# A change to a kernel

A Trainium2 kernel in raw Bass. Each change is traced through the code before it is run; then its result is given, and at the end why.

## The inputs

From the reference program:

~~~python
D_MODEL = 1024
BATCH = 1
SEQ = 2048
DEPTH = 1
D_MIX = D_MODEL
D_HYENA = D_MIX // 2
D_POOL = D_MIX - D_HYENA
HYENA_ORDER = 2
SHORT_CONV = 3
FILTER_EMB = 33
FILTER_HIDDEN = 64
FILTER_INNER = 2
DECAY_TARGET = 1e-2
FAST_DECAY_PCT = 0.3
SLOW_DECAY_PCT = 1.5
POOL_WINDOWS = (2, 4, 8, 16)
N_POOL_GROUPS = len(POOL_WINDOWS)
POOL_GROUP = D_POOL // N_POOL_GROUPS
D_HY_STREAMS = (HYENA_ORDER + 1) * D_HYENA
D_IN_PROJ = D_HY_STREAMS + D_HYENA + 2 * D_POOL
DEEPNORM_ALPHA = (2.0 * DEPTH) ** 0.25
DEEPNORM_BETA = (8.0 * DEPTH) ** -0.25
LN_EPS = 1e-5
kernel_name = "hybrid_hyena_pool_adaln_deepnorm_encoder"
_drawn_inputs = setup_inputs
def setup_inputs(seed: int = 0) -> dict:
    key = jax.random.key(seed)
    ks = jax.random.split(key, 21)
    f32 = jnp.float32
    def nrm(k, shape, scale):
        return jax.random.normal(k, shape, f32) * scale
    n = DEPTH
    return {
        "x": nrm(ks[0], (BATCH, SEQ, D_MODEL), 1.0),
        "c": nrm(ks[1], (BATCH, D_MODEL), 1.0),
        "w_ada": nrm(ks[2], (n, D_MODEL, 3 * D_MODEL), 0.5 * D_MODEL ** -0.5),
        "b_ada": nrm(ks[3], (n, 3 * D_MODEL), 0.02),
        "w_in": nrm(ks[4], (n, D_MODEL, D_IN_PROJ), D_MODEL ** -0.5),
        "b_in": nrm(ks[5], (n, D_IN_PROJ), 0.02),
        "conv_w": nrm(ks[6], (n, SHORT_CONV, D_HY_STREAMS), SHORT_CONV ** -0.5),
        "conv_b": nrm(ks[7], (n, D_HY_STREAMS), 0.02),
        "filt_w1": nrm(ks[8], (n, FILTER_EMB, FILTER_HIDDEN), FILTER_EMB ** -0.5),
        "filt_b1": nrm(ks[9], (n, FILTER_HIDDEN), 0.1),
        "filt_w_inner": nrm(ks[10], (n, FILTER_INNER, FILTER_HIDDEN, FILTER_HIDDEN), FILTER_HIDDEN ** -0.5),
        "filt_b_inner": nrm(ks[11], (n, FILTER_INNER, FILTER_HIDDEN), 0.1),
        "filt_w_out": nrm(ks[12], (n, FILTER_HIDDEN, HYENA_ORDER * 2 * D_HYENA),
                          FILTER_HIDDEN ** -0.5 * (SEQ / 8.0) ** -0.5),
        "filt_freq": 1.0 + nrm(ks[13], (n, FILTER_HIDDEN), 0.1),
        "hyena_bias": nrm(ks[14], (n, HYENA_ORDER, D_HYENA), 1.0),
        "pool_w": nrm(ks[15], (n, N_POOL_GROUPS, POOL_GROUP, POOL_GROUP), POOL_GROUP ** -0.5),
        "pool_scale": 1.0 + nrm(ks[16], (n, D_POOL), 0.1),
        "w_out": nrm(ks[17], (n, D_MIX, D_MODEL), D_MIX ** -0.5 * DEEPNORM_BETA),
        "b_out": nrm(ks[18], (n, D_MODEL), 0.02),
        "ln_g": 1.0 + nrm(ks[19], (n, D_MODEL), 0.05),
        "ln_b": nrm(ks[20], (n, D_MODEL), 0.02),
    }
def setup_inputs(seed=0):
    import zlib
    import numpy as np
    out = dict(_drawn_inputs(seed))
    spreads = {}
    factors = {'b_in': 3.832, 'pool_scale': 8.0, 'b_out': 8.0, 'ln_b': 2.95}
    for name, (base, spread) in spreads.items():
        noise = np.random.default_rng([zlib.crc32(name.encode()), seed]).standard_normal(out[name].shape)
        drawn = base * np.exp(spread * noise) if base else spread * noise
        out[name] = jnp.asarray(drawn.astype(out[name].dtype))
    for name, factor in factors.items():
        out[name] = (out[name] * factor).astype(out[name].dtype)
    return out
~~~

## The kernel

This version passes the check below. Parts that the changes do not touch are left out, as marked.

~~~python
from contextlib import ExitStack
import math
import numpy as np
import concourse.bass as bass
from concourse import mybir
F32 = mybir.dt.float32
F32R = mybir.dt.float32r
ALU = mybir.AluOpType
ACT = mybir.ActivationFunctionType
P = 128
D = 1024
L = 2048
DH = 512
NF = 2 * L
KT = D // P
PROJ = 3 * DH + DH + 2 * DH
EMB, HID = 33, 64
GS = L // P
GF = NF // P
NU = 16
CH = 512
# ... lines 22 to 25 left out
PAD = 8
# ... lines 27 to 30 left out
def _hilo(a, axis):
    hi = _round12(a)
    lo = _round12(np.asarray(a, np.float64) - hi)
    return np.ascontiguousarray(np.stack([hi, lo], axis=axis))
def shape_tables():
# ... lines 36 to 47 left out
    w1s = _hilo(parts[0], 2)
    w1f = _hilo(np.stack(parts, 2), 3)
# ... lines 50 to 53 left out
    iw1 = _hilo(back, 3)
# ... lines 55 to 57 left out
    gen = np.block([[c, -s], [s, c]])
# ... lines 59 to 61 left out
    first = np.zeros((P, P))
    first[0:64, 0:32], first[0:64, 64:96] = np.cos(a0), -np.sin(a0)
    first[0:64, 64] = 1.0 - 2.0 * (n % 2)
    first[64:128, 32:64], first[64:128, 96:128] = np.cos(a32), -np.sin(a32)
    first_inv = first.T.copy()
    first_inv[0] *= 0.5
    first_inv[64] *= 0.5
    at_row = np.array([64 * i + 32 * (t2 // 16 % 2) + 16 * (t2 // 32) + t2 % 16 for i in range(2) for t2 in range(64)])
    side_by_side = np.array([2 * r + i for i in range(2) for r in range(64)])
    def of_filter(a):
        out = np.zeros_like(a)
# ... lines 73 to 88 stand in the diff
    bands = (EMB - 1) // 2
    w = f32(2.0 * math.pi / L) * np.arange(L, dtype=f32)[:, None]
    f = np.linspace(1e-4, bands - 1, bands, dtype=f32)[None, :]
    fw = (f * w).astype(np.float64)
    z = np.concatenate([t, np.cos(fw), -np.sin(fw)], axis=-1).astype(f32)
# ... lines 94 to 97 left out
    z2 = np.concatenate([grouped(z).reshape(L, EMB).T, grouped(z[::-1]).reshape(L, EMB).T], 0)
    dec = np.stack([grouped(dec), grouped(dec[::-1])], 2)
    edge = np.ones((4, 2, PAD))
    for gi, win in enumerate(WINDOWS):
        h = win // 2
        for i in range(h):
            edge[gi, 0, i] = win / (i + h)
        for i in range(h - 1):
            edge[gi, 1, PAD - 1 - i] = win / (1 + i + h)
# ... lines 107 to 114 stand in the diff
def laid_out(given):
    return {"t_xt": np.ascontiguousarray(given["x"][0].T),
            "t_win": np.ascontiguousarray(given["w_in"][0].reshape(KT, P, PROJ // P, P).transpose(2, 1, 0, 3))}
def mm3(nc, out, w, m, start, stop):
    nc.tensor.matmul(out, w[0], m[0], start=start, stop=False, skip_group_check=True)
    nc.tensor.matmul(out, w[0], m[1], start=False, stop=False, skip_group_check=True)
    return nc.tensor.matmul(out, w[1], m[0], start=False, stop=stop, skip_group_check=True)
def f32(ap):
    return ap.bitcast(F32)
def plain(eng, sem, value):
    eng.wait_ge(sem, value)
def after(eng, sem, count):
    if not (isinstance(count, int) and count <= 0):
        eng.wait_ge(sem, count)
U = 4
# ... lines 130 to 132 left out
def pipeline(eng, units, steps, peel=(0,)):
    bodies = units // U
    steps = [step if len(step) == 3 else (*step, 2) for step in steps]
    first = max(1, *(-(-(lag + start) // U) for _, lag, start in steps))
# ... lines 137 to 153 left out
class Scope:
# ... lines 155 to 163 left out
    def sb(self, name, shape, dt=F32):
        return self.ctx.enter_context(self.nc.sbuf_tensor(f"{self.tag}_{name}", shape, dt))
    def ps(self, name, shape):
        return self.ctx.enter_context(self.nc.psum_tensor(f"{self.tag}_{name}", shape, F32))
    def sem(self, name):
        self.semaphores.append(self.nc.alloc_semaphore(f"{self.tag}_{name}"))
        return self.semaphores[-1]
    def sems(self, name, n=2):
        return [self.sem(f"{name}{i}") for i in range(n)]
    def block(self):
        return self.ctx.enter_context(self.nc.Block())
def front(nc, t, hfil, wfil, tabs, scale1, shift, rows):
# ... lines 176 to 180 left out
    with Scope(nc, "net") as s:
# ... lines 182 to 200 left out
        zeroed, loaded, step, split_hi, split_lo, copied = (
            s.sem(n) for n in ("zeroed", "loaded", "step", "split_hi", "split_lo", "copied"))
        lin_done, arg_done, turn_done, fold_done, sin_done = (
            s.sems(n) for n in ("lin_done", "arg_done", "turn_done", "fold_done", "sin_done"))
        w_in, g_in = s.sems("w_in", KT), s.sems("g_in")
        wraw_in, whi_done, wlo_done = (s.sem(n) for n in ("wraw_in", "whi_done", "wlo_done"))
        c_loaded, b_loaded, silu_done, acc_done, sum_done, cols_done, gate_done, prod_done, rows_out = (
            s.sem(n) for n in ("c_loaded", "b_loaded", "silu_done", "acc_done", "sum_done", "cols_done",
# ... lines 209 to 212 left out
        def _(sp):
            sp.dma_start(feat[0:2 * EMB, :], t["t_z"][:, :]).then_inc(loaded, 16)
            with nc.allow_non_contiguous_dma(reason="columns of small vectors"):
                for half in range(2):
                    hs = slice(64 * half, 64 * half + 64)
                    for c, src in ((0, t["filt_b1"]), (3, t["filt_freq"])):
                        sp.dma_start(cols[hs, c:c + 1], src.rearrange("o p -> p o")).then_inc(loaded, 16)
                    sp.dma_start(cols[hs, 1:3], t["filt_b_inner"][0, :, :].rearrange("i p -> p i")).then_inc(loaded, 16)
            sp.wait_ge(zeroed, 1)
            for half in range(2):
                hs = slice(64 * half, 64 * half + 64)
# ... lines 224 to 230 left out
            wsrc = t["w_ada"][0, :, :].rearrange("(k p) n -> p k n", p=P)
            for q in range(2):
                cols_q = slice(2 * D + q * CH, 2 * D + (q + 1) * CH)
                sp.dma_start(wa[:, :, cols_q], wsrc[:, :, cols_q]).then_inc(g_in[q], 16)
            with nc.allow_non_contiguous_dma(reason="columns of small vectors"):
# ... lines 236 to 248 stand in the diff
            pool.wait_ge(zeroed, 1)
            nc.gpsimd.memset(ones[:, :], 1.0).then_inc(zeroed, 1)
            pool.wait_ge(whi_done, 1)
            nc.gpsimd.tensor_tensor(wfil[:, 1, :, :], wraw[:, :, :], f32(wfil[:, 0, :, :]),
                                    ALU.subtract).then_inc(wlo_done, 1)
            pool.wait_ge(wlo_done, 1)
        @block.tensor
        def _(pe):
            def layer_product(layer):
                src, k = (feat, 2 * EMB) if layer == 0 else (h[:, :, :].rearrange("p a b -> p (a b)"), P)
                for a in range(2):
                    if layer:
                        pe.wait_ge(sin_done[a], layer)
                    for c in range(2 * a, 2 * a + 2):
                        mm = nc.tensor.matmul(ps[:, c, :], wl[0:k, layer, :], src[0:k, c * CH:(c + 1) * CH],
                                              start=True, stop=True)
                    mm.then_inc(lin_done[a], 1)
            def gate_product(q):
                pe.wait_ge(g_in[q], 16)
                for k in range(KT):
                    mm = nc.tensor.matmul(ps_gate[0:1, q, :], c_silu[:, k:k + 1],
                                          wa[:, k, 2 * D + q * CH:2 * D + (q + 1) * CH], start=k == 0, stop=k == KT - 1)
                mm.then_inc(sum_done, 1)
# ... lines 272 to 280 left out
            for j in range(16):
                mm = nc.tensor.matmul(ps_cols[:, j:j + 1], acc[:, j * P:(j + 1) * P], ones[:, :], start=True, stop=True,
                                      skip_group_check=True)
            mm.then_inc(sum_done, 1)
        @block.vector
        def _(dve):
            def weigh(k):
                dve.wait_ge(w_in[k], 16)
                if k == 0:
                    dve.wait_ge(silu_done, 1)
                    nc.vector.tensor_scalar(acc[:, :], wa[:, 0, 0:2 * D], c_silu[:, 0:1], None,
                                            ALU.mult).then_inc(acc_done, 1)
                else:
                    dve.wait_ge(acc_done, k)
                    nc.vector.scalar_tensor_tensor(out=acc[:, :], in0=wa[:, k, 0:2 * D], scalar=c_silu[:, k:k + 1],
                                                   in1=acc[:, :], op0=ALU.mult, op1=ALU.add).then_inc(acc_done, 1)
            n = 0
            for layer in range(3):
                for a in range(2):
# ... lines 300 to 302 left out
                    nc.vector.tensor_scalar(arg[:, a, :], psf[:, a, :], cols[:, layer:layer + 1], cols[:, 3:4],
                                            ALU.add, ALU.mult).then_inc(arg_done[a], 1)
                weigh(3 * layer)
                for a in range(2):
                    dve.wait_ge(turn_done[a], 2 * layer + 2)
                    for c in (C1, C2):
                        nc.vector.scalar_tensor_tensor(out=arg[:, a, :], in0=turn[:, a, :], scalar=-c,
                                                       in1=arg[:, a, :], op0=ALU.mult, op1=ALU.add).then_inc(step, 1)
# ... lines 311 to 356 left out
        for step, lag in steps:
# ... lines 358 to 363 left out
def filter_stage1(nc, t, tabs, hfil, wfil, kseq):
    with Scope(nc, "fs1") as s:
        e0 = s.sb("e0", [1, P])
        bias = s.sb("bias", [1, 2, DH])
        tab = [s.sb(f"tab{b}", [P, 2, 2, P], F32R) for b in range(3)]
        dec = [s.sb(f"dec{b}", [P, 2, DH]) for b in range(3)]
        kf = [s.sb(f"k{b}", [P, 2, DH]) for b in range(3)]
# ... lines 371 to 379 left out
        stored = s.sems("stored", 4)
        block = s.block()
        N = 2 * GS
        @block.sync
        def _(sp):
# ... lines 385 to 394 left out
            def store(n):
                sp.wait_ge(evac_done[n % 2], n // 2 + 1)
                sp.dma_start(group_rows(kseq[n % 2], n // 2), xo[n % 4][:, :, :]).then_inc(stored[n % 4], 16)
# ... lines 398 to 408 left out
        def _(pe):
            def gen(n):
# ... lines 411 to 413 left out
                for part, (a, b) in enumerate(((0, 0), (0, 1), (1, 0))):
                    for h in range(2):
                        hs = slice(64 * h, 64 * h + 64)
                        mm = nc.tensor.matmul(gen_ps[r][:, h, :], hfil[hs, a, g, :], wfil[hs, b, o, :],
                                              start=part == 0, stop=part == 2 and (g > 0 or h == 1), skip_group_check=True)
                if g == 0:
                    mm = nc.tensor.matmul(gen_ps[r][:, 0, :], e0[:, :], bias[0:1, o, :], start=False, stop=True,
                                          skip_group_check=True)
                mm.then_inc(gen_done[r], 1)
            def stage1(n):
# ... lines 424 to 427 left out
                for h in range(2):
                    for part, (a, m) in enumerate(((0, khi), (0, klo), (1, khi))):
                        for jj in range(2):
                            js = slice(64 * jj, 64 * jj + 64)
                            mm = nc.tensor.matmul(s1_ps[r][:, jj, :], tab[g % 3][js, h, a, :], m[r3][js, h, :],
                                                  start=h == 0 and part == 0, stop=h == 1 and part == 2,
                                                  skip_group_check=True)
# ... lines 435 to 463 left out
            def evac(n):
                act.wait_ge(s1_done[n % 2], n // 2 + 1)
                after(act, stored[n % 4], 16 * (n // 4))
                nc.scalar.activation(xo[n % 4][:, :, :], s1_ps[n % 2][:, :, :], ACT.Copy).then_inc(evac_done[n % 2], 1)
# ... lines 468 to 511 left out
        n, c, b, bank = q // 4, q % 4, q // 4 % 2, q % 2
# ... lines 513 to 535 left out
    def conv(self, dve, n, step, count, done, parts=1):
# ... lines 537 to 539 left out
        rows = [[self.row[:, PAD - 1 + i:PAD - 1 + i + L].rearrange("p (a j g) -> p j a g", j=parts, g=L // 32 // parts)[:, j]
                 for j in range(parts)] for i in range(3)]
# ... lines 542 to 556 left out
        self.nc, self.pj, self.first, self.base = nc, pj, first, base
# ... lines 558 to 571 left out
        j, use = part % 2, 2 * i + part // 2
# ... lines 573 to 576 left out
        src = self.pj.cv[:, 0:L].rearrange("p (q g) -> p g q", g=GS)
# ... lines 578 to 580 left out
    def read(self, act, i, part):
        j, use = part % 2, 2 * i + part // 2
        act.wait_ge(self.tr_done[j], use + 1)
        after(act, self.st_stored[j], 16 * use)
        self.nc.scalar.activation(self.st[j][:, :, :], self.px[j][:, :], ACT.Copy).then_inc(self.tr_read[j], 1)
    def store(self, sp, vx, i, part):
        j, use = part % 2, 2 * i + part // 2
        sp.wait_ge(self.tr_read[j], use + 1)
        col = P * (self.base + i)
        sp.dma_start(vx[:, 4 * part:4 * part + 4, col:col + P], self.st[j][:, :, :]).then_inc(self.st_stored[j], 16)
# ... lines 591 to 595 left out
        self.nc, self.pj, self.first, self.base = nc, pj, first, base
# ... lines 597 to 607 left out
        q, b, use = 4 * (self.first + 2 * i + 1) + c, c % 2, 2 * i + c // 2
# ... lines 609 to 620 left out
    def store(self, sp, g2, i, c):
        b, use = c % 2, 2 * i + c // 2
        sp.wait_ge(self.g2_done[b], use + 1)
        cols = slice(c * CH, (c + 1) * CH)
        sp.dma_start(g2[self.base + i, :, cols], self.pj.cv[:, cols]).then_inc(self.g2_stored, 16)
# ... lines 626 to 630 left out
def values_and_filters(nc, t, tabs, pj, scale1, shift, kseq, kfreq, vx):
    with Scope(nc, "p1") as s:
        tn = Turned(nc, s, pj, 0, 0)
        xt = [s.sb(f"xt{b}", [P, 2, CH]) for b in range(2)]
        xt += [pj.cv[:, 2 * b * CH:2 * (b + 1) * CH].rearrange("p (a c) -> p a c", a=2) for b in range(2)]
        gen = s.sb("gen", [P, 2, P], F32R)
        first = s.sb("first", [P, 2, P], F32R)
        a = [s.sb(f"a{b}", [P, 2, DH]) for b in range(3)]
        ahi = [s.sb(f"ahi{b}", [P, 2, DH], F32R) for b in range(2)]
        alo = [s.sb(f"alo{b}", [P, 2, DH], F32R) for b in range(2)]
        out = [s.sb(f"out{b}", [P, 2, DH]) for b in range(3)]
        ps = [s.ps(f"ps{b}", [P, 2, CH]) for b in range(2)]
        tabs_in, copied = s.sem("tabs_in"), s.sem("copied")
        xt_in, u_done, uhi_done, ulo_done = (s.sems(n, 4) for n in ("xt_in", "u_done", "uhi_done", "ulo_done"))
        a_in, stored = s.sems("a_in", 3), s.sems("stored", 3)
# ... lines 646 to 648 left out
        N = 2 * NU
# ... lines 650 to 652 left out
        turn_at = {step + 1 + part: (i, part) for step, i in conv_at.items() for part in range(4)}
        S = N + 7
# ... lines 655 to 666 left out
            def store(n):
                sp.wait_ge(even_out[n % 2], n // 2 + 1)
                sp.wait_ge(odd_out[n % 2], n // 2 + 1)
                sp.dma_start(pair_rows(kfreq[n // NU], n % NU), out[n % 3][:, :, :]).then_inc(stored[n % 3], 16)
# ... lines 671 to 745 left out
        def _(act):
# ... lines 747 to 755 left out
            def evac(n):
                act.wait_ge(mm_done[n % 2], n // 2 + 1)
                after(act, stored[n % 3], 16 * (n // 3))
                nc.scalar.activation(out[n % 3][:, 0, :], ps[n % 2][:, 0, :], ACT.Copy).then_inc(even_out[n % 2], 1)
# ... lines 760 to 776 left out
        def _(dve):
# ... lines 778 to 797 left out
            def evac(n):
                dve.wait_ge(mm_done[n % 2], n // 2 + 1)
                after(dve, stored[n % 3], 16 * (n // 3))
                nc.vector.tensor_copy(out[n % 3][:, 1, :], ps[n % 2][:, 1, :]).then_inc(odd_out[n % 2], 1)
# ... lines 802 to 816 left out
def signal_stage1(nc, tabs, pj, vx, xseq, g2):
    with Scope(nc, "p2") as s:
# ... lines 819 to 822 left out
        tab = [s.sb(f"tab{b}", [P, 2, P], F32R) for b in range(3)]
        xo = [s.sb(f"xo{b}", [P, 2, DH]) for b in range(3)]
        ps = [s.ps(f"ps{b}", [P, 2, CH]) for b in range(2)]
        z_in, tab_in, stored = (s.sems(n, 3) for n in ("z_in", "tab_in", "stored"))
        hi_done, lo_done, mm_done, out0, out1 = (s.sems(n) for n in ("hi_done", "lo_done", "mm_done", "out0", "out1"))
        block = s.block()
        first = 16
        S = GS + 6
        chunk_at = {2 * c + 1: c for c in range(8)}
        @block.sync
        def _(sp):
# ... lines 834 to 839 left out
            def store(n):
                sp.wait_ge(out0[n % 2], n // 2 + 1)
                sp.wait_ge(out1[n % 2], n // 2 + 1)
                sp.dma_start(group_rows(xseq, n), xo[n % 3][:, :, :]).then_inc(stored[n % 3], 16)
# ... lines 844 to 856 left out
            for b in range(3):
                sp.wait_ge(stored[b], 16 * len(range(b, GS, 3)))
# ... lines 859 to 866 left out
        def _(pe):
            def unit(n):
# ... lines 869 to 873 left out
                for part, (w, m) in enumerate(((0, zhi), (0, zlo), (1, zhi))):
                    for jj in range(2):
                        js = slice(64 * jj, 64 * jj + 64)
                        mm = nc.tensor.matmul(ps[r][:, jj, :], tab[n % 3][js, w, :], m[r][js, :],
                                              start=part == 0, stop=part == 2, skip_group_check=True)
                mm.then_inc(mm_done[r], 1)
# ... lines 880 to 886 left out
        def _(act):
            def high(n):
                act.wait_ge(z_in[n % 3], 16 * (n // 3) + 16)
                after(act, mm_done[n % 2], n // 2)
                nc.scalar.activation(zhi[n % 2][:, :], z[n % 3][:, :], ACT.Copy).then_inc(hi_done[n % 2], 1)
            def evac(n):
                act.wait_ge(mm_done[n % 2], n // 2 + 1)
                after(act, stored[n % 3], 16 * (n // 3))
                nc.scalar.activation(xo[n % 3][:, 0, :], ps[n % 2][:, 0, :], ACT.Copy).then_inc(out0[n % 2], 1)
# ... lines 896 to 907 left out
        def _(dve):
            def low(n):
                dve.wait_ge(hi_done[n % 2], n // 2 + 1)
                after(dve, mm_done[n % 2], n // 2)
                nc.vector.tensor_tensor(zlo[n % 2][:, :], z[n % 3][:, :], f32(zhi[n % 2][:, :]),
                                        ALU.subtract).then_inc(lo_done[n % 2], 1)
            def evac(n):
                dve.wait_ge(mm_done[n % 2], n // 2 + 1)
                after(dve, stored[n % 3], 16 * (n // 3))
                nc.vector.tensor_copy(xo[n % 3][:, 1, :], ps[n % 2][:, 1, :]).then_inc(out1[n % 2], 1)
            for step in range(S):
                if step < GS:
                    low(step)
                if 0 <= step - 2 < GS:
                    evac(step - 2)
                c = due(chunk_at, step - 2)
                if c is not None and c == 3:
                    gt.conv(dve, 0)
                if c is not None and c >= 4:
                    gt.gate(dve, 0, c - 4)
def spectrum_product(nc, tag, tabs, t, pj, xseq, kfreq, bseq, first, vx=None, g2=None):
# ... lines 929 to 952 stand in the diff
        conv_at = {4 * i + 5: i for i in range(4)}
        turn_at = {4 * i + 6 + part // 2: i for i in range(4) for part in (0, 2)}
        @block.sync
        def _(sp):
            def load_a(n):
# ... lines 958 to 989 stand in the diff
                    if step - 2 in turn_at:
                        i = turn_at[step - 2]
                        for part in range(4):
                            if 4 * i + 6 + part // 2 == step - 2:
                                tn.store(sp, vx, i, part)
                if gt and 0 <= step - 3 < 16 and (step - 3) % 8 >= 4:
                    gt.store(sp, g2, (step - 3) // 8, (step - 3) % 4)
            sp.wait_ge(stored, 16 * NU)
            if tn:
                tn.finish(sp, 4)
            if gt:
                gt.finish(sp, 2)
        @block.gpsimd
# ... lines 1003 to 1041 stand in the diff
                    fwd(step)
                if step < 16:
                    pj.half_chunk(pe, q0 + step, 0)
                if 0 <= step - 1 < NU:
                    inv(step - 1)
                if step < 16:
                    pj.half_chunk(pe, q0 + step, 1)
                if tn and step in turn_at:
                    i = turn_at[step]
                    for part in range(4):
                        if 4 * i + 6 + part // 2 == step:
                            tn.turn(pe, i, part)
# ... lines 1054 to 1082 stand in the diff
                        tn.to_row(act, c // 4, c % 4)
                    elif c % 8 < 4:
# ... lines 1085 to 1117 stand in the diff
                if gt and 0 <= c < 16:
                    if c % 8 == 3:
# ... lines 1120 to 1129 stand in the diff
        x = [s.sb(f"x{b}", [P, 2, DH]) for b in range(2)]
        xhi = s.sb("xhi", [P, 2, DH], F32R)
        xlo = s.sb("xlo", [P, 2, DH], F32R)
        x1 = [s.sb(f"x1{b}", [P, DH]) for b in range(2)]
        z = [s.sb(f"z{b}", [P, DH]) for b in range(2)]
# ... lines 1135 to 1141 left out
        xhi_done, xlo_done = s.sem("xhi_done"), s.sem("xlo_done")
        x_in, x1_in, itab_in, ftab_in, inv_done, z_done, zhi_done, zlo_done, fwd_done, out0, out1, stored = (
            s.sems(n) for n in ("x_in", "x1_in", "itab_in", "ftab_in", "inv_done", "z_done", "zhi_done", "zlo_done",
                                "fwd_done", "out0", "out1", "stored"))
        block = s.block()
        q0 = 40
        S = GS + 7
        chunk_at = {2 * c + 1: c for c in range(8)}
        @block.sync
        def _(sp):
            def load_inv(n):
                if n < GS:
# ... lines 1154 to 1157 left out
                    sp.dma_start(f32(itab[r][:, :, :, :]), tabs["iw1"][n, :, :, :, :]).then_inc(itab_in[r], 16)
                    after(sp, z_done[r], n // 2)
                    sp.dma_start(x1[r][:, :], vx[:, n, DH:2 * DH]).then_inc(x1_in[r], 16)
            def load_fwd(n):
                if n < GS:
                    r = n % 2
                    after(sp, fwd_done[r], n // 2)
                    sp.dma_start(f32(ftab[r][:, :, :]), tabs["w1s"][n, :, :, :]).then_inc(ftab_in[r], 16)
            def store(n):
                r, used = n % 2, n // 2
                sp.wait_ge(out0[r], used + 1)
                sp.wait_ge(out1[r], used + 1)
                sp.dma_start(group_rows(xseq, n), xo[r][:, :, :]).then_inc(stored[r], 16)
# ... lines 1171 to 1187 left out
            for b in range(2):
                sp.wait_ge(stored[b], 16 * GS // 2)
            gt.finish(sp, 1)
        @block.gpsimd
        def _(pool):
            def zlow(n):
# ... lines 1194 to 1196 left out
                nc.gpsimd.tensor_tensor(zlo[r][:, :], z[r][:, :], f32(zhi[r][:, :]),
                                        ALU.subtract).then_inc(zlo_done[r], 1)
# ... lines 1199 to 1205 left out
        def _(pe):
            def inv(n):
# ... lines 1208 to 1211 left out
                for m in range(2):
                    mm = mm3(nc, z_ps[r][:, :], (itab[r][:, m, 0, :], itab[r][:, m, 1, :]),
                             (xhi[:, m, :], xlo[:, m, :]), m == 0, m == 1)
                mm.then_inc(inv_done[r], 1)
            def fwd(n):
# ... lines 1217 to 1221 left out
                for part, (w, m) in enumerate(((0, zhi), (0, zlo), (1, zhi))):
                    for jj in range(2):
                        js = slice(64 * jj, 64 * jj + 64)
                        mm = nc.tensor.matmul(s_ps[r][:, jj, :], ftab[r][js, w, :], m[r][js, :],
# ... lines 1226 to 1238 left out
        def _(act):
# ... lines 1240 to 1249 left out
            def evac(n):
                r, used = n % 2, n // 2
                act.wait_ge(fwd_done[r], used + 1)
                after(act, stored[r], 16 * used)
                nc.scalar.activation(xo[r][:, 0, :], s_ps[r][:, 0, :], ACT.Copy).then_inc(out0[r], 1)
# ... lines 1255 to 1268 left out
        def _(dve):
# ... lines 1270 to 1280 left out
            def evac(n):
                r, used = n % 2, n // 2
                dve.wait_ge(fwd_done[r], used + 1)
                after(dve, stored[r], 16 * used)
                nc.vector.tensor_copy(xo[r][:, 1, :], s_ps[r][:, 1, :]).then_inc(out1[r], 1)
# ... lines 1286 to 1422 left out
def last_inverse(nc, t, tabs, bseq, rows, g2, ya, gate_bias, whl):
    with Scope(nc, "fin") as s:
# ... lines 1425 to 1427 left out
        tab = [s.sb(f"tab{b}", [P, 2, 2, P], F32R) for b in range(4)]
# ... lines 1429 to 1437 left out
        hi_done, lo_done, mm_done, y_done, w_in, w_scaled, whi_done, wlo_done = (
            s.sems(n) for n in ("hi_done", "lo_done", "mm_done", "y_done", "w_in", "w_scaled", "whi_done", "wlo_done"))
# ... lines 1440 to 1485 left out
        def _(act):
# ... lines 1487 to 1493 left out
            def evac(n):
                r = n % 2
                act.wait_ge(mm_done[r], n // 2 + 1)
                after(act, tr_done[r], n // 2)
                nc.scalar.activation(z[r][:, :], z_ps[r][:, :], ACT.Copy).then_inc(z_done[r], 1)
# ... lines 1499 to 1534 left out
def output_norm(nc, t, ya, yp, whl, gate_bias, out):
    with Scope(nc, "out") as s:
        yb = s.sb("yb", [P, 4, L])
        yhi = [s.sb(f"yhi{b}", [P, KT, P], F32R) for b in range(2)]
        ylo = [s.sb(f"ylo{b}", [P, KT, P], F32R) for b in range(2)]
# ... lines 1540 to 1551 left out
        x_in, hi_done, lo_done, mm_done, step, skip_done, sum_done, var_done, root_done, norm_done, scaled, o_done, stored = (
# ... lines 1553 to 1556 left out
        def _(sp):
# ... lines 1558 to 1560 left out
            def load(it, b):
# ... lines 1562 to 1564 left out
                src = t["x"][0, row:row + P, :] if isinstance(it, int) else t["x"][0, bass.ds(row, P), :]
# ... lines 1566 to 1571 left out
            def store(it, b):
                r, used = at(it, b, 2)
                sp.wait_ge(o_done[r], used + 1)
                row = P * (U * it + b)
                dst = out[0, row:row + P, :] if isinstance(it, int) else out[0, bass.ds(row, P), :]
                sp.dma_start(dst, o[r][:, :]).then_inc(stored[r], 16)
# ... lines 1578 to 1582 left out
        def _(pe):
            def unit(it, b):
                r, used = at(it, b, 2)
                after(pe, sum_done[r], used)
                for part in range(2):
                    pe.wait_ge(lo_done[r], 2 * used + part + 1)
                    for h in range(2):
                        cols = slice(h * CH, (h + 1) * CH)
                        for k in range(4 * part, 4 * part + 4):
                            mm = mm3(nc, ps[r][:, h, :], (yhi[r][:, k, :], ylo[r][:, k, :]),
# ... lines 1593 to 1614 left out
        def _(pool):
# ... lines 1616 to 1618 left out
            for n in range(GS):
# ... lines 1620 to 1622 left out
                nc.gpsimd.tensor_tensor(o[b][:, :], res[b][:, :], ln_g[:, :], ALU.mult).then_inc(scaled[b], 1)
                pool.wait_ge(scaled[b], it + 1)
                nc.gpsimd.tensor_tensor(o[b][:, :], o[b][:, :], ln_b[:, :], ALU.add).then_inc(o_done[b], 1)
        @block.vector
        def _(dve):
            def low(it, b):
# ... lines 1629 to 1632 left out
                nc.vector.tensor_tensor(ylo[r][:, 0:4, :], ya[:, :, cols],
                                        f32(yhi[r][:, 0:4, :]), ALU.subtract).then_inc(lo_done[r], 1)
                dve.wait_ge(hi_done[r], 2 * used + 2)
                nc.vector.tensor_tensor(ylo[r][:, 4:8, :], yb[:, :, cols],
                                        f32(yhi[r][:, 4:8, :]), ALU.subtract).then_inc(lo_done[r], 1)
            def skip(it, b):
# ... lines 1639 to 1641 left out
                nc.vector.scalar_tensor_tensor(out=res[r][:, :], in0=x[r][:, :], scalar=ALPHA, in1=gate_bias[:, :],
                                               op0=ALU.mult, op1=ALU.add).then_inc(skip_done[r], 1)
            def norm(it, b):
# ... lines 1645 to 1654 left out
                nc.vector.tensor_tensor(res[r][:, :], ps[r][:, :, :].rearrange("p a b -> p (a b)"), res[r][:, :],
                                        ALU.add).then_inc(sum_done[r], 1)
# ... lines 1657 to 1665 left out
                then(nc.vector.tensor_tensor(sm[r][:, 2:3], sm[r][:, 2:3], sm[r][:, 1:2], ALU.mult))
                then(nc.vector.tensor_scalar(sm[r][:, 2:3], sm[r][:, 2:3], -0.5, 1.5, ALU.mult, ALU.add))
                then(nc.vector.tensor_tensor(sm[r][:, 3:4], sm[r][:, 2:3], sm[r][:, 1:2], ALU.mult))
                assert done[0] == STEPS
                nc.vector.tensor_scalar(res[r][:, :], res[r][:, :], mv[r][:, 0:1], sm[r][:, 3:4],
                                        ALU.subtract, ALU.mult).then_inc(norm_done[r], 1)
            pipeline(dve, GS, [(low, 0), (skip, 0), (norm, 1)])
def encoder_layer(nc, t, out):
# ... lines 1674 to 1676 left out
    kfreq = scratch("kfreq", [2, NF, DH])
    xseq = [scratch(f"xseq{o}", [NF, DH]) for o in range(2)]
    bseq = [scratch(f"bseq{o}", [NF, DH]) for o in range(2)]
    vx = scratch("vx", [P, GS, 2 * DH])
    g2 = scratch("g2", [4, P, L])
# ... lines 1682 to 1688 stand in the diff
        with (nc.sbuf_tensor("hfil", [P, 2, GS, P], F32R, side="right") as hfil,
              nc.sbuf_tensor("wfil", [P, 2, 2, DH], F32R, side="right") as wfil):
            front(nc, t, hfil, wfil, tabs, scale1, shift, rows)
            filter_stage1(nc, t, tabs, hfil, wfil, kseq)
        with Scope(nc, "prj") as u:
            pj = Projection(nc, t, u)
            values_and_filters(nc, t, tabs, pj, scale1, shift, kseq, kfreq, vx)
            signal_stage1(nc, tabs, pj, vx, xseq[0], g2)
            spectrum_product(nc, "p3", tabs, t, pj, xseq[0], kfreq[0], bseq[0], 6, vx=vx)
            between_orders(nc, tabs, pj, vx, bseq[0], xseq[1], g2)
            spectrum_product(nc, "p5", tabs, t, pj, xseq[1], kfreq[1], bseq[1], 12, g2=g2)
            pooling(nc, t, pj, yp)
        with (nc.sbuf_tensor("ya", [P, 4, L], F32, side="right") as ya,
              nc.sbuf_tensor("gate_bias", [P, D], F32, side="right") as gate_bias,
              nc.sbuf_tensor("whl", [P, 2, KT, D], F32R, side="right") as whl):
            last_inverse(nc, t, tabs, bseq[1], rows, g2, ya, gate_bias, whl)
# ... lines 1705 to 1723 left out
~~~

## The check

Each version is built for the chip and then run in the instruction-level simulator with its race detector on. The run must end, and the outputs must be finite and agree with the reference within bounds. A version can fail by a data race, a semaphore race, a deadlock, NaN or inf, wrong values, a read of memory that it has not written, or a refusal by the build. The simulator fills memory that was never written with NaN and refuses most reads of bytes that still belong to an earlier tile.

## Change 1, to the kernel above

~~~diff
--- before.py
+++ after.py
@@ -73,16 +73,14 @@
         out[np.ix_(at_row, side_by_side)] = a
         return out
     def forward(mats):
-        out = np.zeros((P, 4, P))
+        out = np.zeros((P, 2, P))
         for i in range(2):
-            for o in range(2):
-                out[at_row, 2 * i + o, 64 * i:64 * i + 64] = mats[i][:, 64 * o:64 * o + 64]
+            out[at_row, i, :] = mats[i]
         return out
     def backward(mats):
         out = np.zeros((P, 2, P))
         for i in range(2):
-            for o in range(2):
-                out[64 * o:64 * o + 64, i, at_row] = mats[o][64 * i:64 * i + 64, :]
+            out[:, i, at_row] = mats[i]
         return out
     f32 = np.float32
     t = np.linspace(0.0, 1.0, L, dtype=f32)[:, None]
@@ -107,8 +105,7 @@
     return {
         "t_w1f": w1f, "t_w1s": w1s, "t_iw1": iw1,
         "t_kgen": _hilo(of_filter(gen), 1), "t_kfirst": _hilo(of_filter(first), 1),
-        "t_f0": _hilo(forward((first, gen)), 2), "t_f1": _hilo(forward((gen, gen)), 2),
-        "t_i0": _hilo(backward((first_inv, gen.T)), 2), "t_i1": _hilo(backward((gen.T, gen.T)), 2),
+        "t_fwd": _hilo(forward((first, gen)), 2), "t_inv": _hilo(backward((first_inv, gen.T)), 2),
         "t_z": np.ascontiguousarray(z2), "t_decay": np.ascontiguousarray(dec),
         "t_edge": np.ascontiguousarray(edge, f32), "t_eye": np.eye(P, dtype=f32),
     }
@@ -236,13 +233,13 @@
                 sp.dma_start(b_cols[:, :], t["b_ada"][0, 0:2 * D].rearrange("(k p) -> p k", p=P)).then_inc(b_loaded, 16)
             sp.dma_start(b_gate[:, :], t["b_ada"][:, 2 * D:3 * D]).then_inc(b_loaded, 16)
             sp.dma_start(b_out[:, :], t["b_out"]).then_inc(b_loaded, 16)
-            for name in ("w1f", "kgen", "kfirst", "f0", "f1", "i0", "i1"):
+            for name in ("w1f", "kgen", "kfirst", "fwd", "inv"):
                 sp.dma_start(tabs[name], t["t_" + name]).then_inc(copied, 16)
             sp.wait_ge(prod_done, 1)
             sp.wait_ge(gate_done, 1)
             sp.dma_start(rows, gate[:, :, :]).then_inc(rows_out, 16)
             sp.wait_ge(rows_out, 16)
-            sp.wait_ge(copied, 7 * 16)
+            sp.wait_ge(copied, 5 * 16)
         @block.gpsimd
         def _(pool):
             nc.gpsimd.memset(wl[:, :, :], 0.0).then_inc(zeroed, 1)
@@ -929,24 +926,25 @@
     with Scope(nc, tag) as s:
         tn = Turned(nc, s, pj, first, 4) if vx is not None else None
         gt = Gated(nc, s, pj, first, 2) if g2 is not None else None
-        fwd_tab = s.sb("fwd", [P, 4, 2, P], F32R)
-        inv_tab = [s.sb(f"inv{b}", [P, 2, 2, P], F32R) for b in range(2)]
+        fwd_tab = s.sb("fwd", [P, 2, 2, P], F32R)
+        inv_tab = s.sb("inv", [P, 2, 2, P], F32R)
         a = [s.sb(f"a{b}", [P, 2, DH]) for b in range(2)]
         ahi = s.sb("ahi", [P, 2, DH], F32R)
         alo = s.sb("alo", [P, 2, DH], F32R)
-        kf = [s.sb(f"kf{b}", [P, 2, DH]) for b in range(2)]
+        k_re = [s.sb(f"k_re{b}", [P, 2, DH]) for b in range(2)]
+        k_im = s.sb("k_im", [P, 2, DH])
         y = s.sb("y", [P, 2, DH])
-        by_im = s.sb("by_im", [P, 2, DH])
+        us = s.sb("us", [P, 2, DH])
         yhi = s.sb("yhi", [P, 2, DH], F32R)
         ylo = s.sb("ylo", [P, 2, DH], F32R)
         out = s.sb("out", [P, 2, DH])
         u_ps = s.ps("u", [P, 2, CH])
         b_ps = s.ps("b", [P, 2, CH])
-        f_in, i_in, real_bins = s.sem("f_in"), s.sem("i_in"), s.sem("real_bins")
-        a_in, k_in = s.sems("a_in"), s.sems("k_in")
-        ahi_done, alo_done, u_done, mul_done, y_done, yhi_done, ylo_done, b_done, out_done, stored = (
-            s.sem(n) for n in ("ahi_done", "alo_done", "u_done", "mul_done", "y_done", "yhi_done",
-                               "ylo_done", "b_done", "out_done", "stored"))
+        f_in, i_in, kim_in, real_bins = s.sem("f_in"), s.sem("i_in"), s.sem("kim_in"), s.sem("real_bins")
+        a_in, kre_in = s.sems("a_in"), s.sems("kre_in")
+        ahi_done, alo_done, u_done, swap_done, straight_done, turn_done, y_done, yhi_done, ylo_done, b_done, out_done, stored = (
+            s.sem(n) for n in ("ahi_done", "alo_done", "u_done", "swap_done", "straight_done", "turn_done", "y_done",
+                               "yhi_done", "ylo_done", "b_done", "out_done", "stored"))
         block = s.block()
         q0 = 4 * first
         S = NU + 8
@@ -958,32 +956,38 @@
                 if n < NU:
                     after(sp, alo_done, n - 1)
                     sp.dma_start(a[n % 2][:, :, :], pair_rows(xseq, n)).then_inc(a_in[n % 2], 16)
-            def load_k(n):
+            def k_rows(n, o):
+                return kfreq[256 * n:256 * n + 256, :].rearrange("(i r o) c -> o r i c", i=2, o=2)[o]
+            def load_k_re(n):
                 if n < NU:
-                    after(sp, mul_done, 2 * n - 2)
-                    src = kfreq[256 * n:256 * n + 256, :].rearrange("(p i) c -> p i c", i=2)
-                    sp.dma_start(kf[n % 2][:, :, :], src).then_inc(k_in[n % 2], 16)
+                    after(sp, straight_done, n - 1)
+                    for h in range(2):
+                        sp.dma_start(k_re[n % 2][64 * h:64 * h + 64, :, :], k_rows(n, 0)).then_inc(kre_in[n % 2], 16)
+            def load_k_im(n):
+                if n < NU:
+                    after(sp, turn_done, n)
+                    for h in range(2):
+                        sp.dma_start(k_im[64 * h:64 * h + 64, :, :], k_rows(n, 1)).then_inc(kim_in, 16)
             def store(n):
                 sp.wait_ge(out_done, n + 1)
                 sp.dma_start(pair_rows(bseq, n), out[:, :, :]).then_inc(stored, 16)
-            sp.dma_start(f32(fwd_tab[:, :, :, :]), tabs["f0"][:, :, :, :]).then_inc(f_in, 16)
+            sp.dma_start(f32(fwd_tab[:, :, :, :]), tabs["fwd"][:, :, :, :]).then_inc(f_in, 16)
             load_a(0)
-            load_k(0)
-            for b in range(2):
-                sp.dma_start(f32(inv_tab[b][:, :, :, :]), tabs[f"i{b}"][:, :, :, :]).then_inc(i_in, 16)
+            load_k_re(0)
+            load_k_im(0)
             load_a(1)
-            load_k(1)
+            sp.dma_start(f32(inv_tab[:, :, :, :]), tabs["inv"][:, :, :, :]).then_inc(i_in, 16)
+            load_k_re(1)
             if tn:
                 sp.dma_start(tn.eye[:, :], t["t_eye"][:, :]).then_inc(tn.eye_in, 16)
-            sp.wait_ge(u_done, 1)
-            sp.dma_start(f32(fwd_tab[:, :, :, :]), tabs["f1"][:, :, :, :]).then_inc(f_in, 16)
-            for step in range(S):
+            for step in range(S):
+                if step < NU:
+                    load_k_re(step + 2)
+                    load_k_im(step + 1)
+                if 0 <= step - 1 < NU:
+                    store(step - 1)
                 if step < NU:
                     load_a(step + 2)
-                if 0 <= step - 2 < NU:
-                    store(step - 2)
-                if step < NU:
-                    load_k(step + 2)
                     if step % 4 == 2:
                         pj.load_w(sp, first + step // 4 + 2)
                 if tn:
@@ -1003,39 +1007,30 @@
         def _(pool):
             for n in range(S):
                 if n < NU:
-                    pool.wait_ge(mul_done, 2 * n + 2)
-                    if n == 0:
-                        pool.wait_ge(real_bins, 2)
-                    nc.gpsimd.tensor_tensor(y[:, 0, :], y[:, 0, :], by_im[:, 1, :], ALU.subtract).then_inc(y_done, 1)
-                    nc.gpsimd.tensor_tensor(y[:, 1, :], y[:, 1, :], by_im[:, 0, :], ALU.add).then_inc(y_done, 1)
                     if n % 4 == 1:
                         pj.split_w(pool, first + n // 4 + 1)
         @block.tensor
         def _(pe):
             def fwd(n):
                 pe.wait_ge(alo_done, n + 1)
-                after(pe, mul_done, 2 * n)
-                if n < 2:
-                    pe.wait_ge(f_in, 16 * n + 16)
-                for o in range(2):
-                    for i in range(2):
-                        k = 2 * i + o
-                        mm = mm3(nc, u_ps[:, o, :], (fwd_tab[:, k, 0, :], fwd_tab[:, k, 1, :]),
-                                 (ahi[:, i, :], alo[:, i, :]), i == 0, i == 1)
+                after(pe, swap_done, 2 * n)
+                after(pe, straight_done, n)
+                if n == 0:
+                    pe.wait_ge(f_in, 16)
+                for i in range(2):
+                    k = 0 if n == 0 and i == 0 else 1
+                    mm = mm3(nc, u_ps[:, i, :], (fwd_tab[:, k, 0, :], fwd_tab[:, k, 1, :]),
+                             (ahi[:, i, :], alo[:, i, :]), True, True)
                 mm.then_inc(u_done, 1)
             def inv(n):
                 pe.wait_ge(ylo_done, n + 1)
                 after(pe, out_done, n)
                 if n == 0:
-                    pe.wait_ge(i_in, 32)
-                tab = inv_tab[1 if n else 0]
+                    pe.wait_ge(i_in, 16)
                 for i in range(2):
-                    for part, (w, m) in enumerate(((0, yhi), (0, ylo), (1, yhi))):
-                        for o in range(2):
-                            rows = slice(64 * o, 64 * o + 64)
-                            mm = nc.tensor.matmul(b_ps[:, o, :], tab[rows, i, w, :], m[rows, i, :],
-                                                  start=i == 0 and part == 0, stop=i == 1 and part == 2,
-                                                  skip_group_check=True)
+                    k = 0 if n == 0 and i == 0 else 1
+                    mm = mm3(nc, b_ps[:, i, :], (inv_tab[:, k, 0, :], inv_tab[:, k, 1, :]),
+                             (yhi[:, i, :], ylo[:, i, :]), True, True)
                 mm.then_inc(b_done, 1)
             for step in range(S):
                 if step < NU:
@@ -1054,29 +1049,28 @@
         @block.scalar
         def _(act):
             def ahigh(n):
-                act.wait_ge(a_in[n % 2], 16 * (n // 2) + 16)
-                after(act, u_done, n)
-                nc.scalar.activation(ahi[:, :, :], a[n % 2][:, :, :], ACT.Copy).then_inc(ahi_done, 1)
+                if n < NU:
+                    act.wait_ge(a_in[n % 2], 16 * (n // 2) + 16)
+                    after(act, u_done, n)
+                    nc.scalar.activation(ahi[:, :, :], a[n % 2][:, :, :], ACT.Copy).then_inc(ahi_done, 1)
+            def swap(n):
+                act.wait_ge(u_done, n + 1)
+                after(act, y_done, n)
+                nc.scalar.activation(us[0:64, :, :], u_ps[64:128, :, :], ACT.Copy, scale=-1.0).then_inc(swap_done, 1)
+                nc.scalar.activation(us[64:128, :, :], u_ps[0:64, :, :], ACT.Copy).then_inc(swap_done, 1)
             def yhigh(n):
-                act.wait_ge(y_done, 2 * n + 2)
+                act.wait_ge(y_done, n + 1)
                 after(act, b_done, n)
                 nc.scalar.activation(yhi[:, :, :], y[:, :, :], ACT.Copy).then_inc(yhi_done, 1)
             def evac(n):
                 act.wait_ge(b_done, n + 1)
                 after(act, stored, 16 * n)
                 nc.scalar.activation(out[:, :, :], b_ps[:, :, :], ACT.Copy).then_inc(out_done, 1)
+            ahigh(0)
             for step in range(S):
                 if step < NU:
-                    ahigh(step)
-                if 0 <= step - 2 < NU:
-                    evac(step - 2)
-                if 0 <= step - 1 < NU:
-                    yhigh(step - 1)
-                if tn and step - 1 in turn_at:
-                    i = turn_at[step - 1]
-                    for part in range(4):
-                        if 4 * i + 6 + part // 2 == step - 1:
-                            tn.read(act, i, part)
+                    swap(step)
+                    ahigh(step + 1)
                 c = step - 1
                 if 0 <= c < 16:
                     if tn:
@@ -1085,33 +1079,53 @@
                         gt.to_row(act, c // 8, c % 4)
                     else:
                         gt.silu(act, c // 8, c % 4)
+                if 0 <= step - 1 < NU:
+                    evac(step - 1)
+                if tn and step - 1 in turn_at:
+                    i = turn_at[step - 1]
+                    for part in range(4):
+                        if 4 * i + 6 + part // 2 == step - 1:
+                            tn.read(act, i, part)
+                if step < NU:
+                    yhigh(step)
         @block.vector
         def _(dve):
             def alow(n):
-                dve.wait_ge(ahi_done, n + 1)
-                after(dve, u_done, n)
-                nc.vector.tensor_tensor(alo[:, :, :], a[n % 2][:, :, :], f32(ahi[:, :, :]), ALU.subtract).then_inc(alo_done, 1)
+                if n < NU:
+                    dve.wait_ge(ahi_done, n + 1)
+                    after(dve, u_done, n)
+                    nc.vector.tensor_tensor(alo[:, :, :], a[n % 2][:, :, :], f32(ahi[:, :, :]),
+                                            ALU.subtract).then_inc(alo_done, 1)
             def ylow(n):
                 dve.wait_ge(yhi_done, n + 1)
                 after(dve, b_done, n)
                 nc.vector.tensor_tensor(ylo[:, :, :], y[:, :, :], f32(yhi[:, :, :]), ALU.subtract).then_inc(ylo_done, 1)
-            def multiply(n):
+            def straight(n):
                 dve.wait_ge(u_done, n + 1)
-                dve.wait_ge(k_in[n % 2], 16 * (n // 2) + 16)
+                dve.wait_ge(kre_in[n % 2], 32 * (n // 2) + 32)
                 after(dve, ylo_done, n)
-                nc.vector.tensor_tensor(y[:, :, :], u_ps[:, :, :], kf[n % 2][:, 0:1, :].broadcast_to([P, 2, DH]),
-                                        ALU.mult).then_inc(mul_done, 1)
-                after(dve, y_done, 2 * n)
-                nc.vector.tensor_tensor(by_im[:, :, :], u_ps[:, :, :], kf[n % 2][:, 1:2, :].broadcast_to([P, 2, DH]),
-                                        ALU.mult).then_inc(mul_done, 1)
                 if n == 0:
-                    dve.wait_ge(mul_done, 2)
-                    nc.vector.tensor_copy(y[0:1, 1, :], by_im[0:1, 1, :]).then_inc(real_bins, 1)
+                    dve.wait_ge(kim_in, 32)
+                    nc.vector.tensor_copy(k_re[0][64:65, 0, :], k_im[64:65, 0, :]).then_inc(real_bins, 1)
                     dve.wait_ge(real_bins, 1)
-                    nc.vector.memset(by_im[0:1, :, :], 0.0).then_inc(real_bins, 1)
+                    nc.vector.memset(k_im[0:1, 0, :], 0.0).then_inc(real_bins, 1)
+                    nc.vector.memset(k_im[64:65, 0, :], 0.0).then_inc(real_bins, 1)
+                    dve.wait_ge(real_bins, 3)
+                nc.vector.tensor_tensor(y[:, :, :], u_ps[:, :, :], k_re[n % 2][:, :, :], ALU.mult).then_inc(straight_done, 1)
+            def turned(n):
+                dve.wait_ge(swap_done, 2 * n + 2)
+                dve.wait_ge(kim_in, 32 * n + 32)
+                nc.vector.tensor_tensor(us[:, :, :], us[:, :, :], k_im[:, :, :], ALU.mult).then_inc(turn_done, 1)
+            def add(n):
+                dve.wait_ge(turn_done, n + 1)
+                nc.vector.tensor_tensor(y[:, :, :], y[:, :, :], us[:, :, :], ALU.add).then_inc(y_done, 1)
+            alow(0)
             for step in range(S):
                 if step < NU:
-                    alow(step)
+                    straight(step)
+                    turned(step)
+                    add(step)
+                    alow(step + 1)
                 c = step - 2
                 if tn and step in conv_at:
                     tn.conv(dve, conv_at[step])
@@ -1120,10 +1134,8 @@
                         gt.conv(dve, c // 8)
                     elif c % 8 >= 4:
                         gt.gate(dve, c // 8, c % 4)
-                if 0 <= step - 1 < NU:
-                    ylow(step - 1)
                 if step < NU:
-                    multiply(step)
+                    ylow(step)
 def between_orders(nc, tabs, pj, vx, bseq, xseq, g2):
     with Scope(nc, "p4") as s:
         gt = Gated(nc, s, pj, 10, 1)
@@ -1682,7 +1694,7 @@
     yp = scratch("yp", [4, P, L])
     rows = scratch("rows", [2, D])
     tabs = {n: scratch("own_" + n, list(t["t_" + n].shape))
-            for n in ("w1f", "w1s", "iw1", "kgen", "kfirst", "f0", "f1", "i0", "i1")}
+            for n in ("w1f", "w1s", "iw1", "kgen", "kfirst", "fwd", "inv")}
     with Scope(nc, "all") as s:
         scale1 = s.sb("scale1", [P, KT])
         shift = s.sb("shift", [P, KT])
~~~

### Trace

1. Hunks in order.
- `forward`/`backward` tables shrink to [P,2,P], one full 128×128 matrix per index; `t_fwd`, `t_inv` replace four tables.
- `front`: five copies instead of seven; `copied` wait 80.
- `spectrum_product` buffers: `fwd_tab` [P,2,2,P], one `inv_tab`, `k_re[2]`, `k_im`, `us` replace `kf`, `by_im`. New semaphores `kim_in`, `kre_in`, `swap_done`, `straight_done`, `turn_done`.
- Sync: `load_k_re`, `load_k_im`, two DMAs each; store moves to step-1; the `f1` reload goes.
- Pool: the subtract and add on `y` go, with waits on `mul_done` and `real_bins`.
- PE: `fwd`, `inv` run one `mm3` group per bank i of `u_ps`, `b_ps`.
- ACT: new `swap` reads `u_ps`, writes `us`; order changes.
- DVE: `straight`, `turned`, `add` replace `multiply`.
- `tabs` names updated.

2. Counts. `copied`: five names × 16 = 80, as waited. `kre_in[n%2]` gains 32 per load: n=0 waits 32, n=2 waits 64, n=15 waits 32·7+32=256 after eight loads on slot 1. Can load n+2 fill the count for load n? It waits `straight_done` ≥ n+1, which follows the wait of `straight(n)`. `kim_in`: `load_k_im(n+1)` waits `turn_done` ≥ n+1, behind `turned(n)`'s wait for 32n+32. Each wait asks for the full total issued so far. `f_in` and `i_in` have one DMA and a wait of 16.

3. Space and operands. Per partition the old set held `fwd` 4 KiB, `inv` 4 KiB, `kf` 8 KiB, `by_im` 4 KiB = 20 KiB. The new one holds 2+2+8+4+4 = 20 KiB; PSUM is unchanged. `k_rows` has shape [64,2,512], matching `k_re[..][64h:64h+64,:,:]`. The `real_bins` operands start at partitions 0 and 64. `swap` reads PSUM from partition 64 and writes SBUF from 0; the Trainium skill does not say whether ScalarE may shift partitions this way, so nothing rests on it.

4. First writers. `k_re[0]`, `k_im`, `k_re[1]` are loaded on all 128 partitions (h=0,1) before the loop. `us` is written in both halves by `swap`, and `turned` waits `swap_done` ≥ 2n+2. The copy from `k_im[64:65,0,:]` follows `kim_in` ≥ 32, the memsets follow `real_bins` ≥ 1, and the multiply follows `real_bins` ≥ 3, so `turned(0)` sits behind them too. No unwritten read appears.

5. Deadlock? Trip 0: ACT `ahigh(0)`, DVE `alow(0)`, PE `fwd(0)` gives `u_done`=1. ACT `swap(0)`, `ahigh(1)`; DVE `straight(0)`, `turned(0)`, `add(0)` give `y_done`=1; `alow(1)`; ACT `yhigh(0)`; DVE `ylow(0)`. PE step 1: `fwd(1)` needs `alo_done` 2, `swap_done` 2, `straight_done` 1, all reached. `inv(0)` needs `ylo_done` 1. ACT step 1: `swap(1)`, `evac(0)` on `b_done` 1, `yhigh(1)` on `y_done` 2. Sync step 1: `load_k_re(3)` needs `straight_done` 2, `load_k_im(2)` needs `turn_done` 2; `turned(1)` needs only `load_k_im(1)` from step 0. Then `store(0)`. Last trip: `inv(15)`, `evac(15)`, `store(15)` fall at step 16 < S=24, `stored` ends at 256. No cycle among printed lines; the waits inside `pj`, `tn` and `gt` methods are partly left out.

6. Buffer reuse. `fwd(n)` overwrites `u_ps` after `swap_done` ≥ 2n and `straight_done` ≥ n, covering both readers of trip n-1. `swap(n)` overwrites `us` after `y_done` ≥ n, the `add(n-1)` that read it. `straight(n)` overwrites `y` after `ylo_done` ≥ n, and `ylow(n-1)` itself waited for `yhi_done` ≥ n. `a[n%2]` is reloaded after `alo_done` ≥ n-1. `out` is rewritten after `stored` ≥ 16n. All closed by those lines.

7. Who reads `u_ps` at once? Before the change only DVE read it. Now:
ACT: `act.wait_ge(u_done, n + 1)`, `after(act, y_done, n)`, then reads `u_ps[64:128,:,:]` and `u_ps[0:64,:,:]`.
DVE: `dve.wait_ge(u_done, n + 1)`, `kre_in`, `after(dve, ylo_done, n)`, then reads `u_ps[:,:,:]`.
`u_ps` is [P,2,512] fp32, two banks; the DVE read covers all four quadrants of both, and the ACT reads cover the same banks. For n=0, `swap` waits only on `u_done` ≥ 1; `straight` waits on `u_done`, DMAs and `real_bins`. For n=7, `swap` waits `y_done` ≥ 7 (trip 6) and `straight` waits `ylo_done` ≥ 7 (trip 6). `ylow(6)` follows `yhigh(6)`, which precedes `swap(7)` on ACT, so it says nothing about `swap(7)`. The `swap_done` wait stands in `turned`, after `straight`. `swap` never waits on `straight_done`. The same holds for n=15. The Trainium skill, "PSUM — Partial Sum Buffer", states that two engines on one bank and quadrant at once raise a collision error, ScalarE read against VectorE read included, and advises guarding by bank and quadrant rather than address. Both reads are released by the same `u_done` increment and nothing orders them: a bank conflict on every trip.

8. Neighbours on DVE. `straight(n)` writes `y` and signals `straight_done`. `add(n)` reads and rewrites `y` but waits only `turn_done` ≥ n+1. `turned(n)` waits on `swap_done` and `kim_in`, never on `straight_done`. The removed Pool code waited `mul_done` ≥ 2n+2, the count of both products; the new code waits on the count of the second. The Trainium skill, "VectorE: DVE Perf Modes", warns that the drain does not make a same-engine read-after-write safe, and notes that one intervening op removed the stale read in measurement. Here `turned` intervenes and `add` waits for its completion, so this is a weaker suspicion.

9. Values. `fwd` applies `first` for (n=0,i=0) and `gen` elsewhere, as before; output rows are real in 0–63, imaginary in 64–127. Rows r<64: y = u_re·k_re + (−u_im)·k_im. Rows ≥64: u_im·k_re + u_re·k_im. That is the complex product. `kfreq` row 128i+2r+o equals old row 2p+o with p=64i+r. Bin 0: row 64 of i=0 takes `k_im` as its factor and both cross terms are zeroed, matching the old `real_bins` code. `inv` contracts `backward` [:,k,at_row] over 128 rows into bank i; the old code put the block index on o and wrote bank o, so `out[:, i, :]` keeps its layout. Each group opens with start=True in its own bank. No wrong value follows.

10. Weighing. Counts, space, first writes, ordering of reuse and arithmetic close. The unordered ACT and DVE reads of both banks of `u_ps` (step 7) are certain in structure from trip 0 of "p3" and are met first. The missing `straight_done` edge before `add` (step 8) comes just after and is also a race. The forecast is a data race, as a PSUM bank conflict on `u_ps`.

Verdict before the run: it fails with a data race (chance of passing: 12 in 100).

### Result

The version failed with a data race.

~~~text
PsumBankConflict: PSUM bank conflict (core 0): DVE READ(p3_u) and the earlier Activation READ(p3_u) both use PSUM bank 4, partitions 0-31, and nothing orders them: the earlier instruction is Activation instruction #242 and engine DVE is only synchronized with Activation instructions through #240.
Prior Instruction I-5154 : ACT Activation out=[dt.float32@p3_us_set+65536:[[1024, 64], [1, 1024]]] in=[dt.float32@p3_u_set:[[1024, 64], [1, 1024]], 0, 1, 0] func=ActivationFunctionType.Copy  update:S[p3_swap_done]++1
Current Instruction I-5447 : DVE TensorTensor wait:S[p3_real_bins]>=3 out=[dt.float32@p3_y_set:[[1024, 128], [1, 1024]]] in=[dt.float32@p3_u_set:[[1024, 128], [1, 1024]], dt.float32@p3_k_re0_set:[[1024, 128], [1, 1024]]] op=AluOpType.mult  update:S[p3_straight_done]++1
~~~

## Trying a fix

Step 7 found it: ACT #242, the first `swap(0)` read of `p3_u`, against DVE's `straight(0)`, after `p3_real_bins` reached 3, in bank 4, partitions 0-31. `straight` needs `turned`'s `swap_done` count, covering both ACT reads. A `straight_done` wait before `add` is added too.

~~~diff
--- before.py
+++ after.py
@@ -1103,4 +1103,5 @@
             def straight(n):
                 dve.wait_ge(u_done, n + 1)
+                dve.wait_ge(swap_done, 2 * n + 2)
                 dve.wait_ge(kre_in[n % 2], 32 * (n // 2) + 32)
                 after(dve, ylo_done, n)
@@ -1118,4 +1119,5 @@
                 nc.vector.tensor_tensor(us[:, :, :], us[:, :, :], k_im[:, :, :], ALU.mult).then_inc(turn_done, 1)
             def add(n):
+                dve.wait_ge(straight_done, n + 1)
                 dve.wait_ge(turn_done, n + 1)
                 nc.vector.tensor_tensor(y[:, :, :], y[:, :, :], us[:, :, :], ALU.add).then_inc(y_done, 1)
~~~

Both reads in `swap(n)` now finish before `straight(n)` reads `u_ps`, and `add(n)` sees a finished write of `y`. No cycle is added: `swap(n)` needs only `u_done` and the earlier `y_done`, and `turned(n)` already waited for the same count. No buffer or increment changes. The remaining risk is a second fault behind the first, in the reordered `tn` and `gt` work whose lines are partly left out; the printed orders close. Chance of passing: 85 in 100.

The patched version passed the check.

The pass confirms that ordering both `swap(n)` copies before `straight(n)` cures the collision; the patched version was not run on a chip. It gives up the overlap of the two readers, even on different banks of `u_ps`. The extra wait in `add` was not tested alone. "the first `swap(0)` read" is wrong: input from partition 0 and output at `+65536`, row 64 of `us`, mark the second copy.

## Why change 1 failed

The deciding rule is from the Trainium skill, "PSUM — Partial Sum Buffer": two engines may not use one bank and quadrant at once, reads included. Before the change only DVE read `u_ps`, and `u_done` and `mul_done` kept those reads apart from PE's writes. A chip would be harmed when the reads overlap: the page reports a collision error and mostly wrong data for colliding readers.

The trace in hindsight. Step 7 decided it, and the message bears it out on trip 0 of "p3". Step 1 is wrong that the `backward` tables shrink: `backward` built `[P, 2, P]` before the change too, and only `forward` went from four matrices to two. Step 10 overstates one point: it calls the missing `straight_done` wait before `add` a race, which no run shows. Step 8's suspicion falls away: `turned(n)` comes after `straight(n)` on DVE, and `add(n)` already waited for `turned(n)`'s own increment, `turn_done` ≥ n+1.

Step 3's doubt about ScalarE shifting partitions is settled for the build and the simulator, since the patched version keeps the shift and passes; the chip is not run. Step 9's arithmetic is borne out by the same pass, as the products and sum are unchanged. Step 5 rested partly on left-out waits inside the `pj`, `tn` and `gt` methods; the patched version ran to its end with them.

To carry over. When a change lets another engine read or write a PSUM bank, check that waits, directly or through a chain, order the two accesses wherever they share a bank and quadrant, reads against reads included. A common wait on the producer releases both at once and orders nothing between them.
